# A change to a kernel

A Trainium2 kernel in Tile. Each change is traced through the code before it is run; then its result is given, and at the end why.

## The inputs

From the reference program:

~~~python
D_MODEL = 1024
BATCH = 1
SEQ = 512
DEPTH = 1
HEAD_DIM = 64
Q_BLOCK = 128
A_HEADS = 4
A_PATTERNS = ((128, 1), (512, 4), (2048, 16))
A_GROUPS = 3
A_WIDTH = A_HEADS * HEAD_DIM
B_HEADS = 4
B_WIDTH = B_HEADS * HEAD_DIM
IDX_HEADS = 4
IDX_DIM = 64
TOPK_MAX = 256
C_HEADS = 4
C_WIDTH = C_HEADS * HEAD_DIM
C_LORA_W = 32
C_LORA_A = 32
C_LORA_G = 64
C_LORA_V = 16
C_IN = 3 * C_WIDTH + C_LORA_W + C_LORA_A + C_LORA_G
C_GN_EPS = 64e-5
D_HEADS = 4
D_INNER = D_HEADS * HEAD_DIM
D_GROUPS = 2
D_STATE = 64
D_CONV = 4
D_CHUNK = 128
D_XBC = D_INNER + 2 * D_GROUPS * D_STATE
D_NORM_EPS = 1e-5
N_BRANCH = 4
BRANCH_WIDTH = 256
N_EXPERT_GROUPS = 4
EXPERTS_PER_GROUP = 8
N_EXPERTS = N_EXPERT_GROUPS * EXPERTS_PER_GROUP
TOP_K_EXPERTS = 2
D_EXPERT = 512
MOE_BLOCK = 128
LN_EPS = 1e-5
DEEPNORM_ALPHA = (2 * DEPTH) ** 0.25
DEEPNORM_BETA = (8 * DEPTH) ** -0.25
IN_WIDTH = sum(size for _, size in IN_SEGMENTS)
_first_inputs = first_inputs
_narrow_inputs = first_inputs
def setup_inputs(seed=0):
    out = dict(first_inputs(seed))
    for name, value in second_inputs(seed + 1).items():
        if name != "x":
            out[name + "_2"] = value
    return out
def setup_inputs(seed=0):
    import zlib
    import numpy as np
    out = dict(_drawn_inputs(seed))
    spreads = {}
    factors = {'ctx_2': 8.0,
     'c_ctx_2': 5.579,
     'b_ada_2': 8.0,
     'g_attn_2': 8.0,
     'w_in_2': 3.884,
     'g_qa_2': 8.0,
     'w_uq_2': 8.0,
     'g_kva_2': 8.0,
     'w_ukv_2': 6.491,
     'g_mla_q_2': 8.0,
     'g_mla_k_2': 8.0,
     'g_na_q_2': 8.0,
     'g_na_k_2': 8.0,
     'rpb_2': 8.0,
     'w_mla_o_2': 6.539,
     'w_na_o_2': 4.628,
     'w_out_2': 3.965,
     'g_mlp_2': 6.758}
    for name, (base, spread) in spreads.items():
        noise = np.random.default_rng([zlib.crc32(name.encode()), seed]).standard_normal(out[name].shape)
        drawn = base * np.exp(spread * noise) if base else spread * noise
        out[name] = jnp.asarray(drawn.astype(out[name].dtype))
    for name, factor in factors.items():
        out[name] = (out[name] * factor).astype(out[name].dtype)
    return out
~~~

## The kernel

This version passes the check below. Parts that the changes do not touch are left out, as marked.

~~~python
import math
from contextlib import ExitStack
import numpy as np
import concourse.bass as bass
import concourse.tile as tile
from concourse import mybir
F32 = mybir.dt.float32
F32R = mybir.dt.float32r
I32 = mybir.dt.int32
U32 = mybir.dt.uint32
AF = mybir.ActivationFunctionType
OP = mybir.AluOpType
AX = mybir.AxisListType
D = 1024
T = 512
# ... lines 16 to 22 left out
    P = 128
# ... lines 24 to 130 left out
def run(g):
    try:
        while True:
            next(g)
    except StopIteration as e:
        return e.value
def weave(main, fill, k):
    owed = 0.0
    while True:
        try:
            next(main)
        except StopIteration as e:
            return e.value
        owed += k
        while owed >= 1:
            owed -= 1
            next(fill, None)
        yield
# ... lines 149 to 160 left out
class Kernel:
    def __init__(self, tc, A, es):
        self.tc, self.nc, self.A, self.es = tc, tc.nc, A, es
# ... lines 164 to 173 left out
        self.ps_bufs = bufs
        self.pp = es.enter_context(self.tc.tile_pool(name=self.nm("ps"), bufs=1, space=bass.MemoryType.PSUM))
    def nm(self, s):
        self.uid += 1
        return f"{s}_{self.uid}"
    def ps(self, tag="mm", shape=(128, 512)):
        b = self.ps_bufs[tag]
        return self.pp.tile(list(shape), F32, name=self.nm("p" + tag), tag=tag, bufs=b)
    def mm(self, out, lhsT, rhs, start, stop):
        self.nc.tensor.matmul(out, lhsT, rhs, start=start, stop=stop)
    def load_w(self, src2d, n0, n, kc=None, k0=0):
        if kc is None:
            kc = src2d.shape[0] // 128
        raw = self.wp.tile([128, kc, n], F32, name=self.nm("wr"), tag="wr", bufs=self.wr_bufs)
# ... lines 188 to 190 left out
        kc, n = raw.shape[1], raw.shape[2]
        hi = self.wp.tile([128, kc, n], F32R, name=self.nm("wh"), tag="wh", bufs=self.wh_bufs)
        lo = self.wp.tile([128, kc, n], F32R, name=self.nm("wl"), tag="wl", bufs=self.wh_bufs)
# ... lines 194 to 199 left out
    def weights(self, src2d, n0, n, kc=None, k0=0):
# ... lines 201 to 221 left out
    def t512(self, dt=F32, shape=(128, 512)):
        return self.tpool.tile(list(shape), dt, name=self.nm("t"), tag="t512", bufs=self.t_bufs)
    def t1024(self, shape=(128, 1024), dt=F32):
        return self.tpool.tile(list(shape), dt, name=self.nm("t"), tag="t1024", bufs=self.t2_bufs)
    def small(self, shape, dt=F32, bufs=6):
        w = int(np.prod(shape[1:]))
        tag = "s8" if w <= 8 else "s32" if w <= 32 else "s128"
        return self.tpool.tile(list(shape), dt, name=self.nm("s"), tag=tag, bufs={"s8": 24, "s32": 12, "s128": 6}[tag])
    def block1_load(self, bp):
        nc, A = self.nc, self.A
# ... lines 232 to 235 left out
        pv = bp.tile([128, w], F32, name="pv")
        nc.sync.dma_start(pv, A["pv1"])
        self.pv, o = {}, 0
# ... lines 239 to 242 left out
        nc, A = self.nc, self.A
# ... lines 244 to 260 left out
        nc, pv, b = self.nc, self.pv, self.b
        V, S = nc.vector, nc.scalar
# ... lines 263 to 292 left out
        nc, pv, b = self.nc, self.pv, self.b
        V, S = nc.vector, nc.scalar
        cs = slice(128 * p, 128 * p + 128)
        col = lambda n: pv[n][:, p:p + 1]
        t512 = self.t512
        ch = lambda t: t.rearrange("p (c l) -> p c l", l=64)
        pu = self.ps("at")
# ... lines 300 to 302 left out
        pa = self.ps("at")
# ... lines 304 to 315 left out
        wr = t512()
        V.tensor_sub(ch(wr), ch(cum)[:, :, 63:64].to_broadcast([128, 8, 64]), ch(cum))
        Wr = t512()
        S.activation(Wr, wr, AF.Exp, scale=-EM05)
# ... lines 320 to 324 left out
        pn = self.ps("at")
# ... lines 326 to 334 left out
        V.scalar_tensor_tensor(km, km, 1.0, k, op0=OP.add, op1=OP.mult)
# ... lines 336 to 347 left out
        V.scalar_tensor_tensor(rkk, r, col("rk"), km, op0=OP.mult, op1=OP.mult)
        pb = self.ps("at")
# ... lines 350 to 355 left out
        p864 = lambda: ch(self.ps("at"))
# ... lines 357 to 369 left out
                p_ = self.ps("at").rearrange("p (c x) -> p c x", x=128)
# ... lines 371 to 412 left out
            p_ = self.ps("at").rearrange("p (c x) -> p c x", x=128)
# ... lines 414 to 419 left out
        Q = t864()
# ... lines 421 to 423 left out
        V.tensor_tensor(PT, PT, prod(M1, BWn), op=OP.add)
        ph = p864()
# ... lines 426 to 439 left out
        py = p864()
# ... lines 441 to 448 left out
        pm = self.ps("at")
# ... lines 450 to 453 left out
        pvr = self.ps("at")
        self.mm(pvr, b["blk1"], sq, True, True)
        rs = t512()
        S.activation(rs, pvr, AF.Sqrt, scale=1.0 / 64, bias=self.eps[64e-5])
# ... lines 458 to 461 left out
        pg2 = self.ps("at")
        self.mm(pg2, lw[64:128, cs], act[64:128], True, True)
        V.tensor_tensor(Y, Y, pg2, op=OP.mult)
        ob(p, Y)
    def branch_d(self, ob):
        nc, pv, b = self.nc, self.pv, self.b
        V, S = nc.vector, nc.scalar
        t512 = self.t512
# ... lines 470 to 479 left out
        V.tensor_tensor(e[R], u[R], e[R], op=OP.min)
        S.activation(e[R], e[R], AF.Exp)
        V.tensor_scalar(q[R], e[R], 1.0, None, op0=OP.add)
        S.activation(dt[R], q[R], AF.Ln)
        V.tensor_scalar(q[R], q[R], 1.0, None, op0=OP.subtract)
        z = t512()
        V.tensor_scalar(z[R], q[R], 0.0, None, op0=OP.is_equal)
# ... lines 487 to 491 left out
        V.scalar_tensor_tensor(dt[R], u[R], 0.0, q[R], op0=OP.max, op1=OP.add)
# ... lines 493 to 496 left out
        V.tensor_scalar(u[R], dt[R], al[R], None, op0=OP.mult)
# ... lines 498 to 505 left out
        pt = self.ps("tr")
# ... lines 507 to 557 left out
            p = self.ps("at")
# ... lines 559 to 567 left out
            p = self.ps("at")
# ... lines 569 to 580 left out
            p = self.ps("at")
# ... lines 582 to 607 left out
            p, po = self.ps("at"), self.ps("at")
# ... lines 609 to 621 left out
            pm = self.ps("at")
# ... lines 623 to 638 left out
        per = 4 // kt
# ... lines 640 to 656 left out
        V, S = nc.vector, nc.scalar
# ... lines 658 to 690 left out
                    ps = self.ps("at").rearrange("p (a x) -> p a x", a=2)[:, :, :nk]
# ... lines 692 to 699 left out
                po = self.ps("at").rearrange("p (a x) -> p a x", a=4)
# ... lines 701 to 713 left out
        lo = self.t512()
        V.tensor_tensor(lo[R], NM[0][R], NM[1][R], op=OP.min)
        V.tensor_tensor(lo[R], lo[R], NM[2][R], op=OP.min)
# ... lines 717 to 728 left out
                ps = self.ps("at")
# ... lines 730 to 736 left out
        V, S = nc.vector, nc.scalar
# ... lines 738 to 744 left out
        raw = self.wp.tile([128, 8, 132], F32, name=self.nm("wr"), tag="wr", bufs=self.wr_bufs)
# ... lines 746 to 782 left out
                    ps = self.ps("at")
# ... lines 784 to 802 left out
                ps = self.ps("at")
# ... lines 804 to 813 left out
            po = self.ps("at").rearrange("p (a x) -> p a x", a=4)
# ... lines 815 to 833 left out
        V = nc.vector
# ... lines 835 to 849 left out
        V, S = self.nc.vector, self.nc.scalar
# ... lines 851 to 855 left out
        rs, nm = self.small([128, 1]), self.small([128, 1])
# ... lines 857 to 859 left out
        V.tensor_scalar(out, x, rs, nm, op0=OP.mult, op1=OP.add)
        V.tensor_mul(out, out, g)
        V.tensor_add(out, out, b)
    def out_ln1(self, mh, ml, x1d, x1):
        nc, A = self.nc, self.A
        V = nc.vector
        xs = [self.t1024() for _ in range(4)]
        for t in range(4):
            nc.sync.dma_start(xs[t], A["x"][0, t * 128:(t + 1) * 128, :])
        for jj in range(4):
            w = self.weights(A["w_out"][0], 256 * jj, 256)
            for t in range(0, 4, 2):
                p = self.ps().rearrange("p (a x) -> p a x", a=2)
                for i in range(2):
                    self.form_a(p[:, i], (mh, ml), range(8), slice(128 * (t + i), 128 * (t + i) + 128), w, 0, 256)
                    cs = slice(256 * jj, 256 * jj + 256)
                    V.scalar_tensor_tensor(xs[t + i][:, cs], xs[t + i][:, cs], ALPHA, p[:, i], op0=OP.mult, op1=OP.add)
        g = self.t1024()
        nc.sync.dma_start(g, ap_of(A["ln1_g"], 0, [[0, 128], [1, D]]))
        b = self.t1024()
        nc.sync.dma_start(b, ap_of(A["ln1_b"], 0, [[0, 128], [1, D]]))
# ... lines 881 to 887 stand in the diff
        iota = self.c["iota"]
        wr = tl([128, 8, 36], "rw")
        nc.sync.dma_start(wr[:, :, 0:4], A["r_group"][0].rearrange("(c p) n -> p c n", p=128))
        nc.sync.dma_start(wr[:, :, 4:36], A["r_expert"][0].rearrange("(c p) n -> p c n", p=128))
        br = tl([128, 36], "rb")
# ... lines 893 to 895 left out
        pl = self.ps("at").rearrange("p (a x) -> p a x", a=4)
        for t in range(4):
            xt = tl([128, 8, 128], f"x1t{t % 2}")
            for k in range(0, 8, 4):
                pt = self.ps("tr")
# ... lines 901 to 941 left out
        V.tensor_tensor(r4, r4, den.to_broadcast([128, 4, 2]), op=OP.mult)
# ... lines 943 to 950 left out
        pf = self.ps("at").rearrange("p (a x) -> p a x", a=4)
# ... lines 952 to 955 left out
        pc = self.ps("at")
# ... lines 957 to 966 left out
        V.tensor_scalar(nov, cnt, 64.0, None, op0=OP.is_gt)
        V.tensor_scalar(dv, pos, 64.0, None, op0=OP.is_ge)
# ... lines 969 to 979 left out
        V.tensor_scalar(isov, dv, 1.0, None, op0=OP.min)
        V.scalar_tensor_tensor(so, so, 31.0, dv, op0=OP.add, op1=OP.add)
        V.tensor_sub(so, so, ek)
        V.tensor_tensor(so, so, isov, op=OP.mult)
# ... lines 984 to 991 left out
        V.tensor_scalar(ge, dd, 0.0, None, op0=OP.is_ge)
        V.scalar_tensor_tensor(oc, dd, 1.0, ge, op0=OP.is_le, op1=OP.mult)
        V.tensor_tensor(dd, dd, oc, op=OP.mult)
        par, s128 = tl([128, 4, 2], "par"), tl([128, 4, 2], "s128")
        V.tensor_reduce(par, dd, axis=AX.X, op=OP.add)
        V.scalar_tensor_tensor(s128, par, 64.0, pm, op0=OP.mult, op1=OP.add)
# ... lines 998 to 1014 left out
        pt, po = self.ps("at"), self.ps("at")
        n = 0
        for t in range(4):
            for k in range(2):
                e1, e2 = tl([128, 128], f"e1{n % 2}"), tl([128, 64], f"e2{n % 2}")
                V.tensor_scalar(e1, iota, s128[:, t, k:k + 1], None, op0=OP.is_equal)
                V.tensor_scalar(e2, iota[:, 0:64], pm[:, t, k:k + 1], None, op0=OP.is_equal)
                self.mm(pt[:, 0:32], e1, oc[:, n].rearrange("p a c -> p (a c)"), n == 0, n == 7)
# ... lines 1023 to 1029 stand in the diff
            V.scalar_tensor_tensor(f[:, 1], f[:, 1], -1.0, z, op0=OP.add, op1=OP.add)
# ... lines 1031 to 1037 stand in the diff
        V.tensor_tensor(b2, bc(ov), bi, op=OP.is_gt)
        V.tensor_mul(b1, b1, b2)
        V.tensor_tensor(b1, b1, bc(iota[:, 0:32]), op=OP.mult)
        fe = tl([1, 17], "fe")
        V.tensor_reduce(fe[:, 0:16], b1, axis=AX.X, op=OP.add)
# ... lines 1043 to 1061 stand in the diff
                    self.tp(p[:, 128 * i:128 * i + rows], xg[:rows, 128 * (k + i):128 * (k + i) + 128])
                S.copy(xt[:, k:k + 4, :rows], p.rearrange("p (a x) -> p a x", a=4)[:, :, :rows])
            pgu = []
            for name in ("e_gate", "e_up"):
                p = self.ps()
                for h in range(2):
                    w = [wtile(name, e, h) for e in es_]
                    for k in range(4):
# ... lines 1070 to 1075 stand in the diff
            V.tensor_tensor(s[:rows], s[:rows], pgu[1][:rows], op=OP.mult)
            ht = mp.tile([128, 4, 128], F32, name=self.nm("ht"), tag="s2", bufs=4)
            p = self.ps("tr")
            for i in range(4):
                self.tp(p[:, 128 * i:128 * i + rows], s[:rows, 128 * i:128 * i + 128])
            S.copy(ht[:, :, :rows], p.rearrange("p (a x) -> p a x", a=4)[:, :, :rows])
            py = [self.ps("at") for _ in range(2)]
            for h in range(2):
                w = [wtile("e_down", e, h) for e in es_]
                for f in range(2):
                    for half in range(2):
                        for i in range(n):
# ... lines 1088 to 1104 stand in the diff
        nb = nc.values_load(ie[0:1, 16:17], min_val=0, max_val=16)
        with tc.For_i(0, nb, 1) as b:
            er = mp.tile([1, 1], I32, name="er", tag="er", bufs=1)
            nc.sync.dma_start(er, eid[:, bass.ds(b, 1)])
# ... lines 1109 to 1130 stand in the diff
                y = tl(D)
# ... lines 1132 to 1137 stand in the diff
        pv = gp.tile([128, 2, w], F32, name="pv2")
        nc.sync.dma_start(pv, A["pv2"].rearrange("l p w -> p l w"))
# ... lines 1140 to 1151 left out
    def ada(self, l):
        nc, A = self.nc, self.A
        V, S = nc.vector, nc.scalar
        wa = A["w_ada_2"][l]
        cv = self.cvec.rearrange("p (k v) -> p k v", v=2)
        for part in (1, 0, 2, 4, 3, 5):
# ... lines 1158 to 1173 left out
            else:
                pt = self.ps("tr")
# ... lines 1176 to 1185 left out
            yield
    def rstd(self, shape, ss, n, eps=1e-6):
        r = self.small(shape)
# ... lines 1189 to 1194 stand in the diff
        xn = []
        for x in xs:
            y, ss = self.t1024(), self.small([128, 1])
            S.activation(y, x, AF.Square, accum_out=ss)
            r = self.rstd([128, 1], ss, D)
            V.tensor_scalar(y, x, r, None, op0=OP.mult)
            xn.append(y)
# ... lines 1202 to 1209 stand in the diff
            p = p[:, 0:128 * nt]
            S.activation(hi[-1][:, k % 2], p, AF.Identity, scale=a[:, k:k + 1], bias=sh[:, k:k + 1])
# ... lines 1212 to 1217 stand in the diff
        n = len(kcs)
# ... lines 1219 to 1228 left out
    def lora(self, l, col, nch, gain, h, nt):
        V, S = self.nc.vector, self.nc.scalar
        N = 128 * nt
# ... lines 1232 to 1239 stand in the diff
                s_ = self.t512()[:, 0:N]
                S.activation(s_, p, AF.Square)
# ... lines 1242 to 1247 stand in the diff
                self.mm(pr[:, t:t + 1], sq[i][:, 128 * t:128 * t + 128], self.c["ones"][:, 0:1], i == 0, i == nch - 1)
        r = self.rstd([128, nt], pr[:, 0:nt], 128 * nch)
        return (hi, lo), r
    def heads_t(self, src, gain, dst, lo, hi, per):
        for i in range(lo, hi, per):
            pt = self.ps("tr")
# ... lines 1254 to 1259 left out
    def mla_qkv(self, l, h, nt, ctx, want_q):
        nc, A, V, S = self.nc, self.A, self.nc.vector, self.nc.scalar
        pv = self.pv2[l]
# ... lines 1263 to 1273 left out
        def rope(dst, src, tab, k, n):
# ... lines 1275 to 1282 left out
                                sw(sg)[:, :, :, i].to_broadcast([128, n, 2, 8]), op=OP.mult)
# ... lines 1284 to 1290 stand in the diff
                for t in range(nt):
# ... lines 1292 to 1298 stand in the diff
                V.reduce_sum(ss, hv(sq), axis=AX.X)
                r = self.rstd([128, 8], ss, 96)
                V.tensor_tensor(hv(mq[t]), hv(mq[t]), r[:, :, None].to_broadcast([128, 8, 96]), op=OP.mult)
                qr = hv(mq[t])[:, :, 64:96]
# ... lines 1303 to 1309 stand in the diff
            p = self.ps("tr")
            self.fa(p[:, 0:32], h, t, wr, 0, 32)
            k_ = self.small([128, 1, 32])
# ... lines 1313 to 1322 stand in the diff
                self.fa(p, ck, t, w, 512 * half, 512, range(2))
                pv4 = p.rearrange("p (h x) -> p h x", h=4)
                S.activation(hv(kn)[:, 4 * half:4 * half + 4, 0:64], pv4[:, :, 0:64], AF.Copy, scale=rk[:, t:t + 1])
                S.activation(Vt[t][:, 256 * half:256 * half + 256].rearrange("p (h x) -> p h x", h=4), pv4[:, :, 64:128],
# ... lines 1327 to 1335 left out
            k2 = self.small([128, 1, 32])
# ... lines 1337 to 1343 stand in the diff
        pv = self.pv2[l]
        N = 128 * nt
        out = []
        for s, g in ((0, "nq"), (1, "nk")):
# ... lines 1348 to 1354 stand in the diff
                    p = self.ps()[:, 0:256]
                    self.fa(p, h, t, w, 0, 256)
                    sq, ss = self.t512()[:, 0:256], self.small([128, 4])
                    S.activation(sq, p, AF.Square)
                    v4 = lambda a: a.rearrange("p (h x) -> p h x", h=4)
                    V.reduce_sum(ss, v4(sq), axis=AX.X)
                    r = self.rstd([128, 4], ss, 64)
                    xn = self.t512()[:, 0:256]
# ... lines 1363 to 1368 stand in the diff
            w = self.weights(self.w2in[l], 3104 + 1024 + 256 * jj, 256)
            for t in range(nt):
# ... lines 1371 to 1381 stand in the diff
                for i in range(n):
                    self.tp(p[:, 128 * i:128 * i + 128], P[:, 128 * (j + i):128 * (j + i) + 128])
# ... lines 1384 to 1392 left out
    def softmax_rows(self, P, src, m, scale):
        V, S = self.nc.vector, self.nc.scalar
        l = self.small([128, 1])
        V.tensor_scalar(m, m, -scale, None, op0=OP.mult)
        S.activation(P, src, AF.Exp, scale=scale, bias=m, accum_out=l)
        V.reciprocal(l, l)
        V.tensor_scalar(P, P, l, None, op0=OP.mult)
# ... lines 1400 to 1428 stand in the diff
        y = [self.t1024((128, 2, T)) for _ in range(2)]
        for pr in range(4):
            bias = []
            for i in range(2):
                b = self.t1024((128, 4, 256))
                nc.sync.dma_start(b, A["bias2"][l, 2 * pr + i])
                bias.append(b)
            for t in range(4):
                Ps = []
# ... lines 1438 to 1444 stand in the diff
                    P, m = self.t512(), self.small([128, 1])
                    V.scalar_tensor_tensor(P[:, 0:256], p[:, 0:256], 0.125, bias[i][:, t], op0=OP.mult, op1=OP.add)
                    S.activation(P[:, 256:512], p[:, 256:512], AF.Copy, scale=0.125)
                    V.reduce_max(m, P, axis=AX.X)
                    self.softmax_rows(P, P, m, 1.0)
                    Ps.append(P)
                vt = {0: Vt[0:2], 1: Vs[0:2], 2: Vs[1:3], 3: Vt[2:4]}[t] + Vc
# ... lines 1452 to 1468 stand in the diff
                    self.softmax_rows(P[:, 0:nk], p[:, 0:nk], m, 0.125)
                    Ps.append(P)
# ... lines 1471 to 1498 stand in the diff
                wy = self.weights(wo[b], 256 * jj, 256)
                for i in range(2):
                    sg = self.t512()[:, 0:N]
                    S.activation(sg, self.fb(wg, 128 * i, h, nt), AF.Sigmoid)
                    p = self.fb(wy, 128 * i, Y[b], nt, range(4))
                    V.tensor_tensor(sg, sg, p, op=OP.mult)
                    if b == 0:
                        acc[i] = sg
# ... lines 1507 to 1512 stand in the diff
            cs = slice(256 * jj, 256 * jj + 256)
            for t in range(nt):
                p = self.ps()[:, 0:256]
                self.fa(p, (mh, ml), t, w, 0, 256)
# ... lines 1517 to 1522 stand in the diff
        N = 128 * nt
        acc = [self.t1024() for _ in range(nt)]
        for kb in range(4):
# ... lines 1526 to 1539 stand in the diff
                for t in range(nt):
                    p = self.ps()[:, 0:256]
                    self.fa(p, (hh, hl), t, w, 0, 256)
                    if kb == 0:
# ... lines 1544 to 1549 stand in the diff
            V.tensor_add(xs[t], xs[t], acc[t])
    def context(self, kvd):
        nc, A = self.nc, self.A
        xs = [self.t1024() for _ in range(2)]
        for t in range(2):
# ... lines 1555 to 1588 stand in the diff
            NKc.append(k_)
# ... lines 1590 to 1612 stand in the diff
    nc = tc.nc
    with ExitStack() as es:
        k = Kernel(tc, A, es)
        gp = es.enter_context(tc.tile_pool(name="gp", bufs=1))
        k.block2_load(gp)
        k.w2in = A["w_in_2"]
        x1d = tc.dram_tile([T, D], F32, name="x1d")
        x2d = tc.dram_tile([T, D], F32, name="x2d")
        yd = tc.dram_tile([2 * T, D], F32, name="yd")
        rt = tc.dram_tile([T, 2], F32, name="rt")
        gd = [[tc.dram_tile([128, T], F32, name=f"gd{n}_{j}") for j in range(8)] for n in range(4)]
        kvd = k.kv_dram()
        with ExitStack() as ph:
            k.psum(ph, mm=3, tr=2, at=3)
            k.wr_bufs, k.wh_bufs, k.t_bufs, k.t2_bufs = 3, 2, 28, 11
            k.wp = ph.enter_context(tc.tile_pool(name="wp1", bufs=1))
            k.tpool = ph.enter_context(tc.tile_pool(name="tp1", bufs=1))
            k.bp = ph.enter_context(tc.tile_pool(name="bp1", bufs=1))
            with tc.tile_pool(name="xp1", bufs=1) as xp:
# ... lines 1632 to 1643 left out
            with tc.tile_pool(name="mp1", bufs=1) as mp:
                mh = mp.tile([128, 8, T], F32R, name="mh")
                ml = mp.tile([128, 8, T], F32R, name="ml")
                for j in range(8):
                    k.split(mh[:, j], ml[:, j], acc[j])
                x1 = [k.t1024() for _ in range(4)]
# ... lines 1650 to 1683 stand in the diff
# ... lines 1684 to 1705 left out
~~~

## The check

Each version is built for the chip and then run in the instruction-level simulator with its race detector on. The run must end, and the outputs must be finite and agree with the reference within bounds. A version can fail by a data race, a semaphore race, a deadlock, NaN or inf, wrong values, a read of memory that it has not written, or a refusal by the build. The simulator fills memory that was never written with NaN and refuses most reads of bytes that still belong to an earlier tile. Tile gives a tile its slot at its first write; tiles of one tag take their slots in the order in which the code first writes them, while other ready work may be reordered; a deadlock over slots is found when the kernel is built.

## Change 1, to the kernel above

~~~diff
--- before.py
+++ after.py
@@ -881,7 +881,7 @@
         for t in range(4):
             self.layer_norm(xs[t], g, b, x1[t])
             nc.sync.dma_start(x1d[128 * t:128 * t + 128, :], x1[t])
-    def routing(self, rp, x1, rt):
+    def routing(self, rp, ip, x1, rt):
         nc, A = self.nc, self.A
         V, S = nc.vector, nc.scalar
         tl = lambda shape, name, dt=F32: rp.tile(list(shape), dt, name=name)
@@ -1023,7 +1023,7 @@
                 self.mm(po[0:64, 0:32], e2, oo[:, n].rearrange("p a c -> p (a c)"), n == 0, n == 7)
                 n += 1
         def table(p, rows, name):
-            f, i = tl([rows, 2, 16], name + "f"), tl([rows, 2, 16], name, I32)
+            f, i = tl([rows, 2, 16], name + "f"), ip.tile([rows, 2, 16], I32, name=name)
             V.tensor_copy(f, p[:rows, 0:32].rearrange("p (a c) -> p a c", a=2))
             z = tl([rows, 16], name + "z")
             V.tensor_scalar(z, f[:, 1], 0.0, 4096.0, op0=OP.is_equal, op1=OP.mult)
@@ -1031,7 +1031,7 @@
             V.tensor_copy(i, f)
             return i
         idx, io = table(pt, 128, "idx"), table(po, 64, "idxo")
-        b1, b2, ie = tl([1, 16, 32], "b1"), tl([1, 16, 32], "b2"), tl([1, 17], "ie", I32)
+        b1, b2, ie = tl([1, 16, 32], "b1"), tl([1, 16, 32], "b2"), ip.tile([1, 17], I32, name="ie")
         bc = lambda a: a[0:1, None, :].to_broadcast([1, 16, 32])
         bi = iota[0:1, 0:16, None].to_broadcast([1, 16, 32])
         V.tensor_tensor(b1, bc(ovs), bi, op=OP.is_le)
@@ -1043,19 +1043,19 @@
         V.tensor_copy(fe[:, 16:17], ov[0:1, 31:32])
         V.tensor_copy(ie, fe)
         return idx, io, ie
-    def experts(self, mp, idx, io, ie, x1d, yd):
-        nc, A, tc = self.nc, self.A, self.tc
+    def expert_ffn(self, mp, yd):
+        nc, A = self.nc, self.A
         V, S = nc.vector, nc.scalar
         W = {k: A[k][0] for k in ("e_gate", "e_up", "e_down")}
         def wtile(name, e, h):
             kc, n = (4, 512) if name != "e_down" else (2, 1024)
-            t = mp.tile([128, kc, n], F32, name=self.nm("we"), tag="we", bufs=self.we_bufs)
+            t = self.wp.tile([128, kc, n], F32, name=self.nm("we"), tag="wr", bufs=self.wr_bufs)
             src = W[name][e] if isinstance(e, int) else W[name][bass.ds(e, 1)].rearrange("a k n -> (a k) n")
             nc.sync.dma_start(t, src[h * kc * 128:(h + 1) * kc * 128, :].rearrange("(c p) n -> p c n", p=128))
             return t
         def ffn(xg, es_, rows, to):
             n = len(es_)
-            xt = mp.tile([128, 8, 128], F32, name=self.nm("xgt"), tag="x4", bufs=6)
+            xt = mp.tile([128, 8, 128], F32, name=self.nm("xgt"), tag="x4", bufs=4)
             for k in range(0, 8, 4):
                 p = self.ps("tr")
                 for i in range(4):
@@ -1070,6 +1070,7 @@
                         for i in range(n):
                             o = slice(64 * i, 64 * i + 64)
                             self.mm(p[o], xt[:, 4 * h + k, o], w[i][:, k], h == 0 and k == 0, h == 1 and k == 3)
+                    yield
                 pgu.append(p)
             s = mp.tile([128, 512], F32, name=self.nm("sg"), tag="s2", bufs=4)
             S.activation(s[:rows], pgu[0][:rows], AF.Silu)
@@ -1088,17 +1089,22 @@
                             o = slice(64 * i, 64 * i + 64)
                             self.mm(py[half][o], ht[:, 2 * h + f, o], w[i][:, f, 512 * half:512 * half + 512],
                                     h == 0 and f == 0, h == 1 and f == 1)
-            y = mp.tile([128, D], F32, name=self.nm("y"), tag="x4", bufs=6)
+                yield
+            y = mp.tile([128, D], F32, name=self.nm("y"), tag="x4", bufs=4)
             for half in range(2):
                 V.tensor_copy(y[:rows, 512 * half:512 * half + 512], py[half][:rows])
             nc.gpsimd.indirect_dma_start(out=yd, out_offset=bass.IndirectOffsetOnAxis(ap=to, axis=0),
                                          in_=y[:rows], in_offset=None, bounds_check=2 * T - 1, oob_is_err=False)
+        return ffn
+    def experts(self, mp, ffn, idx, x1d):
+        nc = self.nc
         for i in range(16):
-            xg = mp.tile([128, D], F32, name=self.nm("xg"), tag="x4", bufs=6)
+            xg = mp.tile([128, D], F32, name=self.nm("xg"), tag="x4", bufs=4)
             nc.gpsimd.indirect_dma_start(out=xg, out_offset=None, in_=x1d,
                                          in_offset=bass.IndirectOffsetOnAxis(ap=idx[:, 0, i:i + 1], axis=0))
-            ffn(xg, [2 * i, 2 * i + 1], 128, idx[:, 1, i:i + 1])
-            yield
+            yield from ffn(xg, [2 * i, 2 * i + 1], 128, idx[:, 1, i:i + 1])
+    def experts_rest(self, mp, ffn, io, ie, x1d):
+        nc, tc = self.nc, self.tc
         tab, eid = tc.dram_tile([64, 2, 16], I32, name="ovtab"), tc.dram_tile([1, 16], I32, name="oveid")
         nc.sync.dma_start(tab, io)
         nc.sync.dma_start(eid, ie[:, 0:16])
@@ -1109,22 +1115,22 @@
             ir = mp.tile([64, 2], I32, name="ir", tag="ir", bufs=1)
             nc.sync.dma_start(ir, tab[:, :, bass.ds(b, 1)].rearrange("p a b -> p (a b)"))
             ev = nc.values_load(er[0:1, 0:1], engines=(mybir.EngineType.SP,), min_val=0, max_val=31)
-            xg = mp.tile([64, D], F32, name=self.nm("xg"), tag="x4", bufs=6)
+            xg = mp.tile([64, D], F32, name=self.nm("xg"), tag="x4", bufs=4)
             nc.gpsimd.indirect_dma_start(out=xg, out_offset=None, in_=x1d,
                                          in_offset=bass.IndirectOffsetOnAxis(ap=ir[:, 0:1], axis=0))
-            ffn(xg, [ev], 64, ir[:, 1:2])
-    def combine(self, mp, rt, x1d, yd, x2):
+            run(ffn(xg, [ev], 64, ir[:, 1:2]))
+    def combine(self, mp, rt, x1d, yd, x2d):
         nc, A = self.nc, self.A
         V = nc.vector
-        tl = lambda w, dt=F32: mp.tile([128, w], dt, name=self.nm("cb"), tag="x4" if w == D else f"cb{w}", bufs=6 if w == D else 4)
-        g, b = tl(D), tl(D)
+        tl = lambda w, dt=F32: mp.tile([128, w], dt, name=self.nm("cb"), tag="x4" if w == D else f"cb{w}", bufs=4)
+        g, b = self.t1024(), self.t1024()
         nc.sync.dma_start(g, ap_of(A["ln2_g"], 0, [[0, 128], [1, D]]))
         nc.sync.dma_start(b, ap_of(A["ln2_b"], 0, [[0, 128], [1, D]]))
         for m in range(4):
             r4 = tl(2)
             perm = lambda t: t.rearrange("(r c) w -> c r w", r=8)[16 * m:16 * m + 16]
             nc.sync.dma_start(r4, perm(rt))
-            x = x2[m]
+            x = tl(D)
             nc.sync.dma_start(x, perm(x1d))
             V.tensor_scalar(x, x, ALPHA, None, op0=OP.mult)
             for k in range(2):
@@ -1132,6 +1138,7 @@
                 nc.sync.dma_start(y, perm(yd.rearrange("(t k) w -> t k w", k=2)[:, k]))
                 V.scalar_tensor_tensor(x, y, r4[:, k:k + 1], x, op0=OP.mult, op1=OP.add)
             self.layer_norm(x, g, b, x)
+            nc.sync.dma_start(x2d[128 * m:128 * m + 128, :], x)
     def block2_load(self, gp):
         nc, A = self.nc, self.A
         w = sum(n for _, n in _PV2)
@@ -1189,6 +1196,8 @@
         self.nc.scalar.activation(r, ss, AF.Sqrt, scale=1.0 / n, bias=self.eps[eps])
         self.nc.vector.reciprocal(r, r)
         return r
+    def t2(self, p, n, dt=F32):
+        return self.t512(dt, (p, 2, n)) if 2 * n <= 512 else self.t1024((p, 2, n), dt)
     def norm_mod(self, xs, a, sh):
         V, S = self.nc.vector, self.nc.scalar
         nt = len(xs)
@@ -1202,8 +1211,8 @@
         hi, lo = [], []
         for k in range(8):
             if k % 2 == 0:
-                hi.append(self.t1024((128, 2, 128 * nt), F32R))
-                lo.append(self.t1024((128, 2, 128 * nt), F32R))
+                hi.append(self.t2(128, 128 * nt, F32R))
+                lo.append(self.t2(128, 128 * nt, F32R))
             p = self.ps("tr")
             for t in range(nt):
                 self.tp(p[:, 128 * t:128 * t + 128], xn[t][:, 128 * k:128 * k + 128])
@@ -1212,6 +1221,8 @@
             h = self.t512()[:, 0:128 * nt]
             V.tensor_scalar(h, p, a[:, k:k + 1], sh[:, k:k + 1], op0=OP.mult, op1=OP.add)
             V.tensor_sub(lo[-1][:, k % 2], h, hi[-1][:, k % 2].bitcast(F32))
+            if k % 2:
+                yield
         return hi, lo
     def fb(self, w, c0, x, nt, kcs=range(8), m=128):
         p = self.ps()
@@ -1232,8 +1243,8 @@
         hi, lo, sq = [], [], []
         for jj in range(nch // 2):
             w = self.weights(self.w2in[l], col + 256 * jj, 256)
-            hi.append(self.t1024((128, 2, N), F32R))
-            lo.append(self.t1024((128, 2, N), F32R))
+            hi.append(self.t2(128, N, F32R))
+            lo.append(self.t2(128, N, F32R))
             for i in range(2):
                 p = self.fb(w, 128 * i, h, nt)
                 g = gain[:, 2 * jj + i:2 * jj + i + 1]
@@ -1242,6 +1253,7 @@
                 S.activation(hi[-1][:, i], p, AF.Copy, scale=g)
                 V.scalar_tensor_tensor(lo[-1][:, i], p, g, hi[-1][:, i].bitcast(F32), op0=OP.mult, op1=OP.subtract)
                 sq.append(s_)
+            yield
         pr = self.ps("tr")
         for t in range(nt):
             for i in range(nch):
@@ -1284,7 +1296,7 @@
             V.tensor_add(dst, a, b)
         Q = None
         if want_q:
-            cq, rq = self.lora(l, 2048, 6, pv["gqa"], h, nt)
+            cq, rq = yield from self.lora(l, 2048, 6, pv["gqa"], h, nt)
             mq = [self.t1024() for _ in range(nt)]
             for jj in range(3):
                 w = self.weights(A["w_uq_2"][l], 256 * jj, 256)
@@ -1292,7 +1304,8 @@
                     p = self.ps()
                     self.fa(p[:, 0:256], cq, t, w, 0, 256, range(6))
                     S.activation(mq[t][:, 256 * jj:256 * jj + 256], p[:, 0:256], AF.Copy, scale=rq[:, t:t + 1])
-            Q = [self.t1024((96, 2, 128 * nt)) for _ in range(4)]
+                yield
+            Q = [self.t2(96, 128 * nt) for _ in range(4)]
             for t in range(nt):
                 sq, ss = self.t1024(), self.small([128, 8])
                 S.activation(sq[:, 0:768], mq[t][:, 0:768], AF.Square)
@@ -1303,7 +1316,8 @@
                 rope(qr, qr, rope_tab(t, 0), 0, 8)
                 self.heads_t(lambda i: hv(mq[t])[:, i], pv["mq"][0:96],
                              lambda i: Q[i // 2][:, :, 128 * t:128 * t + 128], 0, 8, 2)
-        ck, rk = self.lora(l, 2816, 2, pv["gkva"], h, nt)
+                yield
+        ck, rk = yield from self.lora(l, 2816, 2, pv["gkva"], h, nt)
         wr = self.weights(self.w2in[l], 3072, 32)
         kr = []
         for t in range(nt):
@@ -1313,10 +1327,10 @@
             V.tensor_copy(k_[:, 0], p[:, 0:32])
             kr.append(k_)
         w = self.split_w(self.load_w(A["w_ukv_2"][l], 0, D))
-        K = [self.t1024((96, 1024 // (128 * nt), 128 * nt)) for _ in range(8 * 128 * nt // 1024)]
+        K = [self.t2(96, 128 * nt) for _ in range(4)]
         Vt = [self.t512() for _ in range(nt)]
-        per = 1024 // (128 * nt)
         for t in range(nt):
+            yield
             kn = self.t1024()
             for half in range(2):
                 p = self.ps()
@@ -1337,7 +1351,7 @@
             rope(k2, kr[t], rope_tab(t, 1), 1, 1)
             V.tensor_tensor(hv(kn)[:, :, 64:96], k2.to_broadcast([128, 8, 32]), r[:, :, None].to_broadcast([128, 8, 32]), op=OP.mult)
             self.heads_t(lambda i: hv(kn)[:, i], pv["mk"][0:96],
-                         lambda i: K[i // per][:, i % per:i % per + 2, 128 * t:128 * t + 128], 0, 8, 2)
+                         lambda i: K[i // 2][:, :, 128 * t:128 * t + 128], 0, 8, 2)
         return Q, K, Vt
     def na_qkv(self, l, h, nt, want_q):
         A, V, S = self.A, self.nc.vector, self.nc.scalar
@@ -1348,7 +1362,7 @@
             if s == 0 and not want_q:
                 out.append(None)
                 continue
-            tiles = [self.t1024((128, 2, N)) for _ in range(2)]
+            tiles = [self.t2(128, N) for _ in range(2)]
             for jj in range(2):
                 w = self.weights(self.w2in[l], 3104 + 512 * s + 256 * jj, 256)
                 for t in range(nt):
@@ -1363,6 +1377,7 @@
                     V.tensor_tensor(v4(xn), v4(p), r[:, :, None].to_broadcast([128, 4, 64]), op=OP.mult)
                     self.heads_t(lambda i: xn[:, 128 * i:128 * i + 128], pv[g],
                                  lambda i: tiles[jj][:, :, 128 * t:128 * t + 128], 0, 2, 2)
+                yield
             out.append(tiles)
         Vt = [self.t512() for _ in range(nt)]
         for jj in range(2):
@@ -1371,11 +1386,14 @@
                 p = self.ps()[:, 0:256]
                 self.fa(p, h, t, w, 0, 256)
                 S.copy(Vt[t][:, 256 * jj:256 * jj + 256], p)
+            yield
         return out[0], out[1], Vt
+    def score_bank(self):
+        return self.ps("s", (128, 1024)) if "s" in self.ps_bufs else self.ps("at")
     def pair_av(self, Ps, nkt, vals, out):
         PT = []
         for P in Ps:
-            pt = self.t1024((128, nkt, 128))
+            pt = (self.t512 if nkt <= 4 else self.t1024)(shape=(128, nkt, 128))
             for j in range(0, nkt, 4):
                 n = min(4, nkt - j)
                 p = self.ps("tr")
@@ -1400,29 +1418,29 @@
     def mla_attention(self, Q, keys, vals, nt):
         V, S = self.nc.vector, self.nc.scalar
         nk = sum(n for _, n in keys)
-        y = [self.t1024((128, 2, 128 * nt)) for _ in range(2)]
+        y = [self.t2(128, 128 * nt) for _ in range(2)]
         for pr in range(4):
             for t in range(nt):
                 Ps = []
                 for h in (2 * pr, 2 * pr + 1):
-                    p = self.ps("s", (128, 1024))
+                    p = self.score_bank()
                     o = 0
                     for tiles, n in keys:
-                        per = 1024 // n
                         k0 = 0
                         while k0 < n:
                             w = min(n - k0, 512 - o % 512)
                             self.mm(p[:, o:o + w], Q[h // 2][:, h % 2, 128 * t:128 * t + 128],
-                                    tiles[h // per][:, h % per, k0:k0 + w], True, True)
+                                    tiles[h // 2][:, h % 2, k0:k0 + w], True, True)
                             o += w
                             k0 += w
-                    P, m = self.t1024(), self.small([128, 1])
+                    P, m = (self.t512 if nk <= 512 else self.t1024)(), self.small([128, 1])
                     V.reduce_max(m, p[:, 0:nk], axis=AX.X)
                     self.softmax_rows(P[:, 0:nk], p[:, 0:nk], m, 96 ** -0.5)
                     Ps.append(P)
                 po = self.ps()[:, 0:128]
                 self.pair_av(Ps, nk // 128, lambda j, i: vals[j][:, 128 * pr + 64 * i:128 * pr + 64 * i + 64], po)
                 S.copy(y[pr // 2][:, pr % 2, 128 * t:128 * t + 128], po)
+                yield
         return y
     def na_attention(self, l, Q, K, Vt, Vs, Kc, Vc):
         nc, A, V, S = self.nc, self.A, self.nc.vector, self.nc.scalar
@@ -1438,7 +1456,7 @@
                 w0 = _WSTART[t]
                 for i in range(2):
                     hs = slice(64 * i, 64 * i + 64)
-                    p = self.ps("s", (128, 1024))
+                    p = self.score_bank()
                     q = Q[pr // 2][hs, pr % 2, 128 * t:128 * t + 128]
                     self.mm(p[:, 0:256], q, K[pr // 2][hs, pr % 2, w0:w0 + 256], True, True)
                     self.mm(p[:, 256:512], q, Kc[pr // 2][hs, pr % 2, :], True, True)
@@ -1452,17 +1470,18 @@
                 po = self.ps()[:, 0:128]
                 self.pair_av(Ps, 4, lambda j, i: vt[j][:, 128 * pr + 64 * i:128 * pr + 64 * i + 64], po)
                 S.copy(y[pr // 2][:, pr % 2, 128 * t:128 * t + 128], po)
+                yield
         return y
     def na_dense(self, Q, K, Vt, nt):
         V, S = self.nc.vector, self.nc.scalar
         nk = 128 * nt
-        y = [self.t1024((128, 2, nk)) for _ in range(2)]
+        y = [self.t2(128, nk) for _ in range(2)]
         for pr in range(4):
             for t in range(nt):
                 Ps = []
                 for i in range(2):
                     hs = slice(64 * i, 64 * i + 64)
-                    p = self.ps("s", (128, 1024))
+                    p = self.score_bank()
                     self.mm(p[:, 0:nk], Q[pr // 2][hs, pr % 2, 128 * t:128 * t + 128], K[pr // 2][hs, pr % 2, :], True, True)
                     P, m = self.t512(), self.small([128, 1])
                     V.reduce_max(m, p[:, 0:nk], axis=AX.X)
@@ -1471,28 +1490,33 @@
                 po = self.ps()[:, 0:128]
                 self.pair_av(Ps, nt, lambda j, i: Vt[j][:, 128 * pr + 64 * i:128 * pr + 64 * i + 64], po)
                 S.copy(y[pr // 2][:, pr % 2, 128 * t:128 * t + 128], po)
+                yield
         return y
     def split_tiles(self, tiles):
         hi, lo = [], []
         for t in tiles:
-            hi.append(self.t1024(t.shape, F32R))
-            lo.append(self.t1024(t.shape, F32R))
+            hi.append(self.t2(t.shape[0], t.shape[2], F32R))
+            lo.append(self.t2(t.shape[0], t.shape[2], F32R))
             self.split(hi[-1], lo[-1], t)
         return hi, lo
     def gate_rows(self, l, which, v):
         g = self.t1024()
         self.nc.sync.dma_start(g, ap_of(self.gtd[l, which, v], 0, [[0, 128], [1, D]]))
         return g
-    def merge2(self, l, h, ys, xs, v):
+    def load_x(self, xd):
+        xs = [self.t1024() for _ in range(4)]
+        for t in range(4):
+            self.nc.sync.dma_start(xs[t], xd[128 * t:128 * t + 128, :])
+        return xs
+    def merge2(self, l, h, ys, nt, get_x, v):
         A, V, S = self.A, self.nc.vector, self.nc.scalar
-        nt = len(xs)
         N = 128 * nt
         Y = [self.split_tiles(y) for y in ys]
         wo = (A["w_mla_o_2"][l], A["w_na_o_2"][l])
         mh, ml = [], []
         for jj in range(4):
-            mh.append(self.t1024((128, 2, N), F32R))
-            ml.append(self.t1024((128, 2, N), F32R))
+            mh.append(self.t2(128, N, F32R))
+            ml.append(self.t2(128, N, F32R))
             acc = [None, None]
             for b in range(2):
                 wg = self.weights(self.w2in[l], D * b + 256 * jj, 256)
@@ -1507,6 +1531,8 @@
                     else:
                         V.tensor_add(sg, sg, acc[i])
                         self.split(mh[-1][:, i], ml[-1][:, i], sg)
+                yield
+        xs = get_x()
         gt = self.gate_rows(l, 0, v)
         for jj in range(4):
             w = self.weights(A["w_out_2"][l], 256 * jj, 256)
@@ -1517,6 +1543,8 @@
                 u = self.t512()[:, 0:256]
                 V.tensor_tensor(u, p, gt[:, cs], op=OP.mult)
                 V.tensor_add(xs[t][:, cs], xs[t][:, cs], u)
+            yield
+        return xs
     def mlp(self, l, h, xs, v):
         A, V, S = self.A, self.nc.vector, self.nc.scalar
         nt = len(xs)
@@ -1526,14 +1554,15 @@
             hh, hl = [], []
             for jj in range(4):
                 w = self.weights(A["w_ff1_2"][l], D * kb + 256 * jj, 256)
-                hh.append(self.t1024((128, 2, N), F32R))
-                hl.append(self.t1024((128, 2, N), F32R))
+                hh.append(self.t2(128, N, F32R))
+                hl.append(self.t2(128, N, F32R))
                 for i in range(2):
                     p = self.fb(w, 128 * i, h, nt)
                     r = self.t512()[:, 0:N]
                     S.activation(r, p, AF.Relu)
                     V.tensor_mul(r, r, r)
                     self.split(hh[-1][:, i], hl[-1][:, i], r)
+                yield
             for jj in range(4):
                 w = self.weights(A["w_ff2_2"][l], 256 * jj, 256, kc=8, k0=D * kb)
                 cs = slice(256 * jj, 256 * jj + 256)
@@ -1544,6 +1573,7 @@
                         S.copy(acc[t][:, cs], p)
                     else:
                         V.tensor_tensor(acc[t][:, cs], acc[t][:, cs], p, op=OP.add)
+                yield
         gt = self.gate_rows(l, 1, v)
         for t in range(nt):
             V.tensor_mul(acc[t], acc[t], gt)
@@ -1555,34 +1585,38 @@
             nc.sync.dma_start(xs[t], A["ctx_2"][0, 128 * t:128 * t + 128, :])
         for l in range(2):
             m = self.modc[:, l, 1]
-            h = self.norm_mod(xs, m[:, 0], m[:, 1])
-            Q, K, Vt = self.mla_qkv(l, h, 2, True, l == 0)
-            nq, nk, nv = self.na_qkv(l, h, 2, l == 0)
+            h = yield from self.norm_mod(xs, m[:, 0], m[:, 1])
+            Q, K, Vt = yield from self.mla_qkv(l, h, 2, True, l == 0)
+            for i in range(4):
+                nc.gpsimd.dma_start(kvd[l]["K"][i], K[i].rearrange("p a x -> p (a x)"))
             for i in range(2):
-                nc.sync.dma_start(kvd[l]["K"][i], K[i].rearrange("p a x -> p (a x)"))
-                nc.sync.dma_start(kvd[l]["V"][i], Vt[i])
-                nc.sync.dma_start(kvd[l]["NK"][i], nk[i].rearrange("p a x -> p (a x)"))
-                nc.sync.dma_start(kvd[l]["NV"][i], nv[i])
+                nc.gpsimd.dma_start(kvd[l]["V"][i], Vt[i])
             if l == 0:
-                ym = self.mla_attention(Q, [(K, 256)], Vt, 2)
-                yn = self.na_dense(nq, nk, nv, 2)
-                self.merge2(l, h, (ym, yn), xs, 1)
-                h2 = self.norm_mod(xs, m[:, 2], m[:, 3])
-                self.mlp(l, h2, xs, 1)
-    def layer2(self, l, xs, kvd):
+                ym = yield from self.mla_attention(Q, [(K, 256)], Vt, 2)
+            nq, nk, nv = yield from self.na_qkv(l, h, 2, l == 0)
+            for i in range(2):
+                nc.gpsimd.dma_start(kvd[l]["NK"][i], nk[i].rearrange("p a x -> p (a x)"))
+                nc.gpsimd.dma_start(kvd[l]["NV"][i], nv[i])
+            if l == 0:
+                yn = yield from self.na_dense(nq, nk, nv, 2)
+                yield from self.merge2(l, h, (ym, yn), 2, lambda: xs, 1)
+                h2 = yield from self.norm_mod(xs, m[:, 2], m[:, 3])
+                yield from self.mlp(l, h2, xs, 1)
+    def layer2(self, l, xs, xd, kvd):
         nc = self.nc
         m = self.modc[:, l, 0]
-        h = self.norm_mod(xs, m[:, 0], m[:, 1])
-        Q, K, Vt = self.mla_qkv(l, h, 4, False, True)
+        h = yield from self.norm_mod(xs, m[:, 0], m[:, 1])
+        Q, K, Vt = yield from self.mla_qkv(l, h, 4, False, True)
         Kc, Vc, NKc, NVc = [], [], [], []
-        for i in range(2):
-            k_ = self.t1024((96, 4, 256))
+        for i in range(4):
+            k_ = self.t512(shape=(96, 2, 256))
             nc.sync.dma_start(k_.rearrange("p a x -> p (a x)"), kvd[l]["K"][i])
             Kc.append(k_)
+        for i in range(2):
             v_ = self.t512()
             nc.sync.dma_start(v_, kvd[l]["V"][i])
             Vc.append(v_)
-        ym = self.mla_attention(Q, [(Kc, 256), (K, 512)], Vc + Vt, 4)
+        ym = yield from self.mla_attention(Q, [(Kc, 256), (K, 512)], Vc + Vt, 4)
         for i in range(2):
             k_ = self.t512(shape=(128, 2, 256))
             nc.sync.dma_start(k_.rearrange("p a x -> p (a x)"), kvd[l]["NK"][i])
@@ -1590,23 +1624,24 @@
             v_ = self.t512()
             nc.sync.dma_start(v_, kvd[l]["NV"][i])
             NVc.append(v_)
-        nq, nk, nv = self.na_qkv(l, h, 4, True)
+        nq, nk, nv = yield from self.na_qkv(l, h, 4, True)
         vs = []
         for i in range(3):
             v_ = self.t512()
             nc.sync.dma_start(v_[0:64], nv[i][64:128])
             nc.sync.dma_start(v_[64:128], nv[i + 1][0:64])
             vs.append(v_)
-        yn = self.na_attention(l, nq, nk, nv, vs, NKc, NVc)
-        self.merge2(l, h, (ym, yn), xs, 0)
-        h2 = self.norm_mod(xs, m[:, 2], m[:, 3])
-        self.mlp(l, h2, xs, 0)
+        yn = yield from self.na_attention(l, nq, nk, nv, vs, NKc, NVc)
+        xs = yield from self.merge2(l, h, (ym, yn), 4, lambda: self.load_x(xd), 0)
+        h2 = yield from self.norm_mod(xs, m[:, 2], m[:, 3])
+        yield from self.mlp(l, h2, xs, 0)
+        return xs
     def kv_dram(self):
         out = []
         for l in range(2):
             d = {}
-            for k, p, w in (("K", 96, 1024), ("V", 128, 512), ("NK", 128, 512), ("NV", 128, 512)):
-                d[k] = [self.tc.dram_tile([p, w], F32, name=f"kv{k}{l}{i}") for i in range(2)]
+            for k, p, w in (("K", 96, 4), ("V", 128, 2), ("NK", 128, 2), ("NV", 128, 2)):
+                d[k] = [self.tc.dram_tile([p, 512], F32, name=f"kv{k}{l}{i}") for i in range(w)]
             out.append(d)
         return out
 def build(tc, A, out):
@@ -1650,34 +1685,39 @@
                 k.out_ln1(mh, ml, x1d, x1)
         with ExitStack() as ph:
             k.psum(ph, mm=3, tr=2, at=3)
-            k.tpool = ph.enter_context(tc.tile_pool(name="tpe", bufs=1))
-            rp = ph.enter_context(tc.tile_pool(name="rp", bufs=1))
+            ip = ph.enter_context(tc.tile_pool(name="ip", bufs=1))
             mp = ph.enter_context(tc.tile_pool(name="mpe", bufs=1))
-            k.we_bufs = 10
-            x1 = [rp.tile([128, D], F32, name=f"x1_{t}") for t in range(4)]
-            for t in range(4):
-                nc.sync.dma_start(x1[t], x1d[128 * t:128 * t + 128, :])
-            idx, io, ie = k.routing(rp, x1, rt)
-            for _ in k.experts(mp, idx, io, ie, x1d, yd):
-                pass
-            x2 = [mp.tile([128, D], F32, name=f"x2_{t}") for t in range(4)]
-            k.combine(mp, rt, x1d, yd, x2)
-            for t in range(4):
-                nc.sync.dma_start(x2d[128 * t:128 * t + 128, :], x2[t])
+            k.wr_bufs, k.wh_bufs, k.t_bufs, k.t2_bufs = 7, 2, 27, 6
+            k.wp = ph.enter_context(tc.tile_pool(name="wpe", bufs=1))
+            with ExitStack() as rs:
+                k.tpool = rs.enter_context(tc.tile_pool(name="tpr", bufs=1))
+                rp = rs.enter_context(tc.tile_pool(name="rp", bufs=1))
+                x1 = [rp.tile([128, D], F32, name=f"x1_{t}") for t in range(4)]
+                for t in range(4):
+                    nc.sync.dma_start(x1[t], x1d[128 * t:128 * t + 128, :])
+                idx, io, ie = k.routing(rp, ip, x1, rt)
+            with ExitStack() as rs:
+                k.tpool = rs.enter_context(tc.tile_pool(name="tpc", bufs=1))
+                ffn = k.expert_ffn(mp, yd)
+                ctx = k.context(kvd)
+                run(weave(k.experts(mp, ffn, idx, x1d), ctx, 1.25))
+                run(ctx)
+                k.experts_rest(mp, ffn, io, ie, x1d)
+                k.combine(mp, rt, x1d, yd, x2d)
         with ExitStack() as ph:
             k.psum(ph, mm=2, tr=2, s=2)
             rp = ph.enter_context(tc.tile_pool(name="rope", bufs=1))
             k.rope = rp.tile([128, 4, 2, 32], F32, name="rope")
             nc.sync.dma_start(k.rope, A["rope"])
-            k.wr_bufs, k.wh_bufs, k.t_bufs, k.t2_bufs = 3, 2, 13, 28
+            k.wr_bufs, k.wh_bufs, k.t_bufs, k.t2_bufs = 3, 2, 18, 26
             k.wp = ph.enter_context(tc.tile_pool(name="wp2", bufs=1))
             k.tpool = ph.enter_context(tc.tile_pool(name="tp2", bufs=1))
-            k.context(kvd)
-            xs = [k.t1024() for _ in range(4)]
-            for t in range(4):
-                nc.sync.dma_start(xs[t], x2d[128 * t:128 * t + 128, :])
+            xs = k.load_x(x2d)
             for l in range(2):
-                k.layer2(l, xs, kvd)
+                xs = run(k.layer2(l, xs, x2d, kvd))
+                if l == 0:
+                    for t in range(4):
+                        nc.gpsimd.dma_start(x2d[128 * t:128 * t + 128, :], xs[t])
             o = out[0].rearrange("(r c) w -> c r w", r=8)
             for t in range(4):
                 nc.sync.dma_start(o[16 * t:16 * t + 16], xs[t])
~~~

### Trace

1. The hunks in order.
 - `routing`: `idx`, `idxo` and `ie` move from pool `rp` to `ip`.
 - `expert_ffn`, `experts`, `experts_rest`: expert weights move from tag `we` (10) to `wr` (7); `x4` goes from 6 to 4; yields are added, with PSUM `mm` and `at` tiles live across them.
 - `combine`: `g`, `b` become `t1024`; `x` is an `x4` tile stored to `x2d`.
 - `t2`: chooses `t512` when 2n <= 512. It is used in norm_mod, lora, mla_qkv, na_qkv, attention, split_tiles, merge2 and mlp.
 - `K`: four tiles of two heads each; `kvd["K"]` becomes four [96, 512] tiles.
 - `score_bank`: an `at` bank where tag `s` is absent.
 - merge2 reloads `xs` through `get_x`; layer2 returns `xs`.
 - `build`: context runs woven into the expert phase with 27 `t512` and 6 `t1024`; the last phase has 18 and 26.

2. Lifetime of the routing results. `rp` and `tpr` close after `routing`, and `tpc` may take their bytes. The tiles read later are `idx` (gather and scatter offsets), `io` (stored to `ovtab`) and `ie` (`eid` and `values_load`). All three now come from `ip.tile`, and `ip` lives for the whole phase. The `x1` tiles are not read after routing, because combine uses `perm(x1d)`. Nothing dangles.

3. Generators. `norm_mod`, `lora`, `mla_qkv`, `na_qkv`, both attentions, `na_dense`, `merge2` and `mlp` now yield. Their printed calls all use `yield from`, and the returned values pass through it. The loop body uses `run(ffn(...))`, so its code is emitted. Does the weave finish context? Experts yield 4 + 2 = 6 times each, 96 in all, giving 120 fill steps. Context has about 81 yields for l=0 and 11 for l=1. It finishes in the weave, and `run(ctx)` then meets an exhausted generator and returns. Any remainder would be emitted there anyway.

4. PSUM in the woven phase: mm=3, tr=2, at=3, eight banks. An expert keeps the gate bank across yields and then the up bank too: two `mm`. Context needs one `mm` at a time: in merge2 the first `fb` is consumed by the Sigmoid before the second is written, and `po` is copied out before its yield. 2 + 1 = 3. The two `py` banks live across the yield after h=0; context takes one `at` score bank, read by softmax before the next score. 2 + 1 = 3. Neither side keeps `tr` across a yield: `pr` in lora is consumed by `rstd` first. Can interleaving damage open accumulations? The Trainium skill's PSUM page says a `first_mm` clears bits over the whole bank on the quadrants written. The context groups sit in different banks, and the two experts' halves start at partitions 0 and 64, which are different quadrants. Closed.

5. Width of the `at` score bank. In context nk = 256, so `p[:, 0:256]` fits the 512 columns. The 768-wide case runs only in the last phase, where `s` exists. There o=256 gives w=256, then o=512 gives w=256, so no matmul crosses a bank. mm 2 + tr 2 + s 2 x 2 banks = 8.

6. `t512` in context, N=256, 27 slots. norm_mod leaves 8 (`hi` 4, `lo` 4), alive until the gates of merge2.
 - lora with nch=6: 3 + 3 + 6 `sq`, total 20.
 - mla attention: h 8, Q 4, K 4, Vt 2, y 2 = 20; two P and two PT make 24.
 - na_dense: h 8, ym 2, nq/nk/nv 6, y 2 = 18, plus 4.
 - merge2, splitting: h 8, y 4 and Y 8 = 20.
 - merge2, jj=3: h 8, Y 8, mh/ml 8 = 24; `acc[0]`, `acc[1]` = 26; the b=1 `sg` makes 27.
 Does the next `sg` need a 28th? `V.tensor_add(sg, sg, acc[i])` is the last read of `acc[0]`, and the split ends the first `sg`. The second is then 24 + acc[1] + sg = 26. The count reaches the limit exactly and does not exceed it.
 - mlp: h2 8, hh/hl 8, plus r. Fits.

7. `t1024` in context, 6 slots: xs 2; norm_mod adds 2; mla adds mq 2 and sq 1, total 5; kn comes later, after mq. merge2 adds gt 1. mlp adds acc 2 and gt, total 5. `combine` takes `g`, `b` only after context. Scratch inside left-out lines of rope cannot be counted, but `sq` is dead before rope, so two more would still fit.

8. Last phase, N=512, `t1024` 26. At mq: h 8, cq 6, mq 4 = 18; at Q: h 8, mq 4, Q 4 = 16, and sq 17. mla attention: 8 + 4 + 4 + 2 = 18, and P, PT 4 make 22. merge2 gates: h 8, Y 8, mh/ml 8 = 24; xs is loaded after them. mlp: h2 8, acc 4, xs 4, hh/hl 8 = 24; `gt` follows. `t512` 18: Kc 4, Vc 2, Vt 4 = 10 in mla; na holds nv 4, NKc 2, NVc 2, vs 3, P 2, PT 2 = 15. Fits.

9. Shared `wr` and `x4`. Experts load two `wr` tiles and use them before the yield; context's raw tile ends at its split. Both are 8192 bytes: 4 x 512 x 4 and 8 x 256 x 4. `wh`/`wl` belong to context alone. `x4` order is xg, xt, y, next xg; the next xt waits only on the earlier xg, whose transposes come before it. combine needs x and y's within 4. No wait points at later code.

10. Space. Woven phase: 27 x 2048 = 55296; 6 x 4096 = 24576; wr 57344; wh and wl 32768; smalls 768 + 1536 + 3072 = 5376; x4 16384; s2 8192. Sum 199936, plus a few hundred for `ip`, `er`, `ir`, `cb2`. The SBUF page gives about 208 KiB usable, 212992. Last phase: 36864 + 106496 + 24576 + 32768 + 5376 + rope 1024 = 207104; the old sum was 205056. That leaves about 5,700 for `gp` and the constants pool `cst` together; the size of `gp` is left out; its printed tiles are small column vectors. A small risk remains.

11. Data through DRAM. `kvd["K"][i]` receives (96, 2, 256) flattened to 512 and is read back in the same shape; head h is `tiles[h // 2][:, h % 2]` in both writer and reader. Layer 0 reloads `x2d`, equal to its entry `xs`. Its result is stored to `x2d` before layer 1 reloads it in merge2; Tile orders those accesses to one DRAM tile. The gpsimd queue for stores needs no order of its own, since Tile makes the waits.

12. Is `k.rope` read by context before it is created? It is assigned only in the last phase now. `rope_tab` and the top of `rope` are left out. The `ctx` flag appears in no printed body line of mla_qkv, so it acts in the left-out ones; what it chooses cannot be read. No printed line shows an early read.

13. Weighing. The riskiest new access is the 27th `t512` slot in merge2, closed by `V.tensor_add(sg, sg, acc[i])` as the last use of `acc[i]`. PSUM sharing closes at exactly three `mm` and three `at`. The open points are the unseen rope table and the size of `gp`, both of which would give a build refusal. No printed line leads to a fault, so a pass is expected.

Verdict before the run: it passes the check (chance of passing: 80 in 100).

### Result

The version passed the check.

## Why change 1 passed

A near version deadlocked:

~~~text
DeadlockException: Deadlock detected!
Tile t_1598_9620 (needed by I-9622, InstTensorCopy from kernel.py::203) is waiting for a slot of tag 't1024' of pool 'tpc' (bufs=6); all of that tag's slots are held by t_1036_7289, t_1037_7290, t_1594_9612, t_1595_9613, t_1596_9616, t_1597_9617.
Tile wh_1633_9840 (needed by I-9842, InstTensorCopy from kernel.py::195) is waiting for a slot of tag 'wh' of pool 'wpe' (bufs=2); all of that tag's slots are held by wh_1619_9738, wh_1622_9744.
[cut]
~~~

From that version to this one:

~~~diff
--- before.py
+++ after.py
@@ -1496,6 +1496,6 @@
         hi, lo = [], []
         for t in tiles:
-            hi.append(self.t1024(t.shape, F32R))
-            lo.append(self.t1024(t.shape, F32R))
+            hi.append(self.t2(t.shape[0], t.shape[2], F32R))
+            lo.append(self.t2(t.shape[0], t.shape[2], F32R))
             self.split(hi[-1], lo[-1], t)
         return hi, lo
~~~

The place most likely to break is the context's `merge2` inside the expert phase, where tag `t1024` has 6 slots. `Y = [self.split_tiles(y) for y in ys]` makes 2 outputs x 2 tiles x (hi, lo) = 8 tiles, and the `fb(wy, ..., Y[b], ...)` calls read them through `jj` = 3. The two `xs` tiles are also live, because `get_x` is `lambda: xs`. With `self.t1024(t.shape, F32R)` that asks for 10 of 6 slots. The passing lines use `self.t2(t.shape[0], t.shape[2], F32R)`: n is 256, so 2n = 512 selects `t512`, which has 27 slots. At `jj` = 3 the printed tiles need 8 (h) + 8 (Y) + 8 (mh, ml) + 3 = 27.

The near version differs only there. Its message lists six holders, likely the two `xs` (`t_1036_7289`, `t_1037_7290`) and the first output's four halves. `t_1598_9620` is then the fifth half. No Y tile can be released before `jj` = 3, whose work needs `Y[1]` first. The waiting `wh` tile is likely weight loading stuck behind that work.

The rule, from the message and the stated slot behaviour: tiles live together in one tag may not exceed its bufs. Tile found the deadlock at build, so nothing reached a chip.

The trace in hindsight. Steps 6 and 7 decided it: step 6 counts "Y 8" among the `t512` tiles, which leaves the 6 `t1024` slots with xs plus short-lived tiles. Step 7 never quotes `split_tiles`, and step 13 names the 27th `t512` slot as the riskiest place instead of the `t1024` tag that broke the near version.

One number is false. Step 3 says "Context has about 81 yields for l=0"; the printed loops give 4 + 11 + 8 + 6 + 8 + 12 + 4 + 32 = 85. With 11 for l=1 that is 96, still below 120, so the conclusion stands.

Step 10's "its printed tiles are small column vectors" guesses `gp`, since the width of `pv2` is not printed. Step 12 rested on left-out lines. The pass settles both doubts, and the uncounted scratch of step 7.

To carry over. When work is moved into a phase with fewer slots per tag, count for each helper that still allocates from the shrunken tag how many of its tiles live at once, including those a list keeps for later loops. Here `split_tiles` keeps 8 beside 2 `xs` tiles, against 6 slots.
